# A change to a kernel

A Trainium2 kernel in raw Bass. Each change is traced through the code before it is run; then its result is given, and at the end why.

## The inputs

From the reference program:

~~~python
D_MODEL = 1024
BATCH = 1
SEQ = 512
DEPTH = 2
GRID_W = 64
N_MIXERS = 2
NA_HEADS = 16
NA_HEAD_DIM = D_MODEL // NA_HEADS
NA_KH = 8
NA_KW = 16
DA_HEADS = 8
DA_HEAD_DIM = D_MODEL // (2 * DA_HEADS)
Q_BLOCK = 128
T5_BUCKETS = 32
T5_MAX_DIST = 128
D_FF = 2816
CONV_WIDTH = 3
PLE_DIM = 256
N_NORMS = 5
N_A_LAYERS = (DEPTH + 1) // 2
N_B_LAYERS = DEPTH // 2
EPS = 1e-6
DEPTH_2 = 1
CHUNK = 64
HEAD_DIM = 64
N_MIX_HEADS = D_MODEL // HEAD_DIM
MLA_HEADS = N_MIX_HEADS // 4
RWKV_HEADS = (N_MIX_HEADS - MLA_HEADS) // 2
GDN_HEADS = N_MIX_HEADS - MLA_HEADS - RWKV_HEADS
RWKV_WIDTH = RWKV_HEADS * HEAD_DIM
MLA_WIDTH = MLA_HEADS * HEAD_DIM
GDN_WIDTH = GDN_HEADS * HEAD_DIM
MIX_WIDTH = RWKV_WIDTH + MLA_WIDTH + GDN_WIDTH
RWKV_DECAY_LORA = 64
RWKV_ICLR_LORA = 64
RWKV_GATE_LORA = 128
RWKV_GN_EPS = 64e-5
MLA_NOPE_DIM = 64
MLA_ROPE_DIM = 32
MLA_QK_DIM = MLA_NOPE_DIM + MLA_ROPE_DIM
MLA_V_DIM = HEAD_DIM
MLA_Q_LORA = 256
MLA_KV_LORA = 128
ROPE_BASE = 10000.0
def setup_inputs(seed=0):
    out = dict(first_inputs(seed))
    for name, value in second_inputs(seed + 1).items():
        if name != "x":
            out[name + "_2"] = value
    return out
def setup_inputs(seed=0):
    import zlib
    import numpy as np
    out = dict(_drawn_inputs(seed))
    spreads = {}
    factors = {'t5_table': 3.665,
     'ffn_conv_b': 3.503,
     'rwkv_w2_2': 8.0,
     'rwkv_a0_2': 8.0,
     'rwkv_k_k_2': 2.976,
     'rwkv_k_a_2': 2.774,
     'rwkv_gn_g_2': 8.0,
     'rwkv_gn_b_2': 53.357,
     'mla_q_norm_g_2': 8.0,
     'mla_w_uq_2': 2.777,
     'mla_kv_norm_g_2': 8.0,
     'mla_q_qk_g_2': 8.0,
     'mla_k_qk_g_2': 8.0,
     'gdn_o_norm_g_2': 7.171,
     'ln_ffn_g_2': 4.636,
     'rwkv_r_k_2': 2.807}
    for name, (base, spread) in spreads.items():
        noise = np.random.default_rng([zlib.crc32(name.encode()), seed]).standard_normal(out[name].shape)
        drawn = base * np.exp(spread * noise) if base else spread * noise
        out[name] = jnp.asarray(drawn.astype(out[name].dtype))
    for name, factor in factors.items():
        out[name] = (out[name] * factor).astype(out[name].dtype)
    return out
~~~

## The kernel

This version passes the check below. Parts that the changes do not touch are left out, as marked.

~~~python
import math
from collections import namedtuple
from contextlib import ExitStack
import numpy as np
import concourse.bass as bass
from concourse import mybir
F32 = mybir.dt.float32
F32R = mybir.dt.float32r
I32 = mybir.dt.int32
ALU = mybir.AluOpType
ACT = mybir.ActivationFunctionType
AX = mybir.AxisListType
LN_EXP = "natural_log_exp_and_others"
P = 128
S = 512
TT = S // P
# ... lines 17 to 33 left out
CHUNK = 64
NCH = S // CHUNK
MIX_T = 3
MLA_HEADS, MLA_QK, MLA_NOPE, MLA_ROPE = 4, 96, 64, 32
# ... lines 38 to 50 left out
    at = 0
# ... lines 52 to 63 left out
    at = 0
# ... lines 65 to 71 left out
def constants():
    c = np.zeros((P, N_CONSTS), np.float32)
    def put(name, a):
        at, n = CONSTS[name]
        c[:a.shape[0], at:at + a.shape[1]] = a
    i = np.arange(P)
    same = (i[:, None] // CHUNK) == (i[None, :] // CHUNK)
# ... lines 79 to 85 left out
    for lv in range(6):
# ... lines 87 to 98 left out
    pair = np.zeros((P, 3, P), np.float32)
# ... lines 100 to 107 left out
def mla_constants():
    c = np.zeros((P, N_MLA_CONSTS), np.float32)
    def put(name, a):
        at, n = MLA_CONSTS[name]
# ... lines 112 to 118 left out
    half = MLA_ROPE // 2
# ... lines 120 to 129 left out
class Program:
    def __init__(self, nc, ctx, dram):
        self.nc, self.dram = nc, dram
        self.sb = lambda name, shape, dt=F32: ctx.enter_context(nc.sbuf_tensor(name, shape, dt))
# ... lines 134 to 136 left out
        self.H = self.sb("H", [P, DT, S])
# ... lines 138 to 148 left out
    def c(self, name, rows=slice(0, P)):
        at, n = CONSTS[name]
        return self.const[rows, at:at + n]
    def p(self, name, j=0, rows=slice(0, P)):
        return self.par[rows, PARAMS[name] + j:PARAMS[name] + j + 1]
    def refill(self, sp, n, after=0):
# ... lines 155 to 167 left out
class Stage:
# ... lines 169 to 186 left out
    def ps(self, name, shape):
# ... lines 188 to 195 left out
        self.more = []
# ... lines 197 to 340 left out
def down_steps(eng, n, rhs, split, more=0, between=None):
# ... lines 342 to 573 left out
def neighborhood(k, st, sp_, banks, sb, rhs, out):
# ... lines 575 to 587 left out
    t_ps = banks[:, 5:7, :].rearrange("p h (n q) -> p (h n) q", q=P)
# ... lines 589 to 596 left out
    def slot(t, h):
        return 2 * (t % 2) + h
    def half(h):
        return slice(64 * h, 64 * h + 64)
# ... lines 601 to 889 left out
def differential(k, st, sp_, banks, sb, rhs, out, at, rhs_at):
# ... lines 891 to 908 left out
    heads = sb("heads", [P, 2, S])
# ... lines 910 to 914 left out
    t_ps = banks[:, 5, :].rearrange("p (t s) -> p t s", s=P)
# ... lines 916 to 935 left out
    def half(m):
        return slice(64 * m, 64 * m + 64)
# ... lines 938 to 1059 left out
    def vector(dve):
# ... lines 1061 to 1110 left out
        def heads_lo(h):
            dve.wait_ge(out_rounded, h + 1)
            dve.tensor_tensor(sp_.lo(out[h]), heads[:, h % 2, :], sp_.hi(out[h]).bitcast(F32), ALU.subtract).then_inc(out_split, 1)
# ... lines 1114 to 1148 left out
    def scalar(act):
# ... lines 1150 to 1158 left out
        def weights_out(n):
# ... lines 1160 to 1162 left out
            act.activation(wt[:, n % LAG_O, :, :], t_ps, ACT.Copy).then_inc(t_free, 1)
        def values_out(h):
# ... lines 1165 to 1167 left out
            act.activation(vt[:, :, :], t_ps, ACT.Copy).then_inc(t_free, 1)
# ... lines 1169 to 1176 left out
        def head_out(h):
# ... lines 1178 to 1181 left out
            act.activation(heads[:, h % 2, :], o_ps, ACT.Copy).then_inc(o_out, 1)
            act.wait_ge(o_out, h + 1)
            act.activation(sq[:, h % 2, :], heads[:, h % 2, :], ACT.Square).then_inc(squared, 1)
        def round_head(h):
            act.wait_ge(normed, h + 1)
            act.activation(sp_.hi(out[h]), heads[:, h % 2, :], ACT.Copy).then_inc(out_rounded, 1)
# ... lines 1188 to 1232 left out
    def lo_x(dve, j):
        dve.wait_ge(sp_.rhs_rounded, rhs_at + j + 1)
        dve.scalar_tensor_tensor(out=sp_.lo(rhs[j]), in0=k.X[:, j, :], scalar=k.p("g10", j), in1=sp_.hi(rhs[j]).bitcast(F32),
                                 op0=ALU.mult, op1=ALU.subtract).then_inc(sp_.rhs_split, 1)
# ... lines 1237 to 1242 left out
def layer_tail(k, st, sp_, banks, pt, sb, layer, wo_slot, one, two, att, nxt):
# ... lines 1244 to 1281 left out
    def slot(norm, j):
# ... lines 1283 to 1290 left out
    def tensor(pe):
        def weights(c):
            pe.wait_ge(k.chunk_split, g0 + c + 1)
        def wo(pe, j, first, end):
# ... lines 1295 to 1298 left out
            for b in range(first, end):
                mm = sp_.multiply(pe, banks[:, j % 4, :], WO + j, b, wo_slot[b], b == 0, b == DT - 1)
                if j == DT - 1 and b == 3:
                    for pair in range(3):
                        pe.wait_ge(s["wo_gathered"], pair + 1)
# ... lines 1304 to 1375 left out
        for pair in range(2):
            pe.wait_ge(s["out_gathered"], pair + 1)
# ... lines 1378 to 1382 left out
        for pair in range(2, 4):
            pe.wait_ge(s["out_gathered"], pair + 1)
# ... lines 1385 to 1407 left out
    def scalar(act):
# ... lines 1409 to 1422 left out
        def normed(norm, j):
            act.wait_ge(s["added"], DT * norm + j + 1)
            act.activation(sp_.hi(slot(norm, j)), k.X[:, j, :], ACT.Copy, scale=k.p(gains[norm][1], j)).then_inc(sp_.rhs_rounded, 1)
# ... lines 1426 to 1488 left out
    def vector(dve):
        def split_embedding(at, n):
            for b in range(PLE_T):
                dve.wait_ge(s["pt_rounded"], n + b + 1)
                dve.tensor_tensor(sp_.lo(at[b]), pt[:, b, :], sp_.hi(at[b]).bitcast(F32),
                                  ALU.subtract).then_inc(s["pt_split"], 1)
        def lo(norm, j):
            dve.wait_ge(sp_.rhs_rounded, RHS + (DT if norm == 0 else 2 * DT + FT) + j + 1)
            dve.scalar_tensor_tensor(out=sp_.lo(slot(norm, j)), in0=k.X[:, j, :], scalar=k.p(gains[norm][1], j),
                                     in1=sp_.hi(slot(norm, j)).bitcast(F32), op0=ALU.mult,
                                     op1=ALU.subtract).then_inc(sp_.rhs_split, 1)
# ... lines 1500 to 1545 left out
        def gather(pair):
            dve.wait_ge(s["out_squared"], 2 * pair + 2)
            dve.tensor_tensor(k.H[:, 2 * pair, :], k.H[:, 2 * pair, :], k.H[:, 2 * pair + 1, :], ALU.add).then_inc(s["out_gathered"], 1)
# ... lines 1549 to 1586 left out
def layers(k):
    with Stage(k, "l") as st:
# ... lines 1589 to 1597 left out
        def under(prefix, ctx):
            return lambda name, shape, dt=F32: ctx.enter_context(k.nc.sbuf_tensor(f"{prefix}_{name}", shape, dt))
# ... lines 1600 to 1641 left out
def mixer_inputs(k, pi, kr, bi, ki, pc, rows2, cols):
    order = in2_order()
    shifted = [c for c in range(IN_T) if order[c] not in (MISC, G_GATE, G_GATE + 1, G_GATE + 2, M_Q, M_Q + 1, M_KV)]
    with Stage(k, "in2") as st:
# ... lines 1646 to 1673 left out
        with k.nc.Block() as block:
# ... lines 1675 to 1678 left out
            def _(pe):
# ... lines 1680 to 1687 left out
                def key_sums(i):
                    pe.wait_ge(s["kk_squared"], i + 1)
                    pe.wait_ge(s["ln_done"], i) if i else pe.wait_ge(s["gates"], 2 * MIX_T)
                    pe.matmul(bank_a, k.c("heads"), sq, start=True, stop=True).then_inc(s["ss_done"], 1)
                def bonus_sums(i):
# ... lines 1693 to 1695 left out
                    pe.matmul(bank_c, k.c("heads"), pi[:, R_K + i, :], start=True, stop=True).then_inc(s["bs_done"], 1)
# ... lines 1697 to 1702 left out
                def delta_sums(n):
# ... lines 1704 to 1708 left out
                    pe.matmul(side[:, n % 2, :], k.c("heads"), sqs[n % 3], start=True, stop=True).then_inc(s["g_ss_done"], 1)
# ... lines 1710 to 1846 left out
            def _(dve):
# ... lines 1848 to 1873 left out
                def decays(i):
# ... lines 1875 to 1880 left out
                    dve.tensor_tensor(ld, cw, ld, ALU.subtract).then_inc(s["cum"], 1)
# ... lines 1882 to 1905 left out
                def decay_sums():
# ... lines 1907 to 1914 left out
                    dve.tensor_tensor(gl.rearrange("p (c l) -> p c l", l=CHUNK),
                                      g3[:, :, CHUNK - 1:CHUNK].broadcast_to([6, NCH, CHUNK]), g3, ALU.subtract).then_inc(s["gl_done"], 1)
# ... lines 1917 to 1950 left out
                dve.wait_ge(s["bank_free"], IN_T)
        k.g += IN_T
def chunk_operators(k, pi, bi, kr, ki, mt, n0, pc, el, rows, cols):
    U8 = 2 * TT
    LV = 5
    HALF = TT * CHUNK
    PAIRS = 2 * MIX_T
    with Stage(k, "ops") as st:
        slot = [k.H[:, j, :].rearrange("p (u m) -> p u m", m=CHUNK) for j in range(8)]
        A, T, U = slot[0:2], slot[2:4], slot[4:6]
        XT, M = slot[6], slot[7]
        ar = st.sb("ar", [P, 2, U8, 2, CHUNK])
        kx = st.sb("kx", [P, 2, U8, P])
        wu = st.sb("wu", [P, U8, P])
        di = st.sb("di", [P, NCH, CHUNK])
        akr = st.sb("akr", [P, 2, U8, 2, CHUNK])
        v_tok = st.sb("v_tok", [P, 2, TT, P])
        b_tok = st.sb("b_tok", [P, TT, P])
        ki_tok = st.sb("ki_tok", [P, TT, P])
# ... lines 1970 to 1984 stand in the diff
            if i == 0 and n < 6:
                n = (n + 4) % 6
            return SETUP[((0, 9, 20, 31, 42, 51)[i] + n) % 3]
        def key_bank(i, n):
            return SETUP[((18, 29, 40)[i] + n) % 3]
        def keys(i):
# ... lines 1991 to 1994 left out
            return el[:, i - MIX_T, :] if delta(i) else pc[:, i, :]
        def b_of(i):
            return v_tok[:, i % 2, :, :] if delta(i) else b_tok[:, :, :]
        def tiles(x):
            return x.rearrange("p (t s) -> p t s", s=P)
        def units(bk):
            return ps[:, bk, :].rearrange("p (t s) -> p t s", s=P)
        def compact(bk):
            return ps[:, bk, :].rearrange("p (u m) -> p u m", m=CHUNK)
        def half(h):
            return slice(64 * h, 64 * h + 64)
        def over(mask, n=U8):
            return mask.unsqueeze(1).broadcast_to([P, n, CHUNK])
        def level(lv):
            return k.c("levels")[:, lv * CHUNK:(lv + 1) * CHUNK]
        def chunk_of(t, c):
            return slice(t * P + c * CHUNK, t * P + c * CHUNK + CHUNK)
        with k.nc.Block() as block:
            @block.tensor
            def _(pe):
                def turn(src, bk, done):
                    for t in range(TT):
                        mm = pe.transpose(units(bk)[:, t, :], src(t), k.c("ident"))
                    mm.then_inc(s[done], 1)
                def by_keys(lhs, rhs, banks, cols):
                    for t in range(TT):
                        for pair in DIAG:
                            for h, c in pair:
                                mm = pe.matmul(ps[half(c), banks[h], t * cols:(t + 1) * cols], lhs(h, t, c), rhs(h, t, c), start=True, stop=True)
                    return mm
                def setup_rows(i):
# ... lines 2026 to 2028 left out
                    elif i == MIX_T + 1:
                        pe.wait_ge(s["ar_out"], 2 * MIX_T + 2)
                    else:
                        pe.wait_ge(s["a_out"], 2 * i)
                    pe.matmul(ps[:, bank(i, 0), :], bb, rows[1][64:70, :], start=True, stop=True).then_inc(s["bb_done"], 1)
                    if i < MIX_T + 2:
                        pe.wait_ge(s["key_out"], (3, 5)[i - MIX_T])
                    else:
                        pe.wait_ge(s["ar_out"], 2 * i - 1)
                    pe.matmul(ps[:, bank(i, 1), :], bb, rows[2][64:70, :], start=True, stop=True).then_inc(s["bb_done"], 1)
                def setup_tokens(i):
                    if delta(i):
# ... lines 2041 to 2043 left out
                        else:
                            pe.wait_ge(s["ar_out"], 2 * i)
# ... lines 2046 to 2055 left out
                    else:
                        if i == 0:
                            pe.wait_ge(s["a_out"], 2)
# ... lines 2059 to 2063 left out
                        if i == 0:
                            pe.wait_ge(s["ar_out"], 1)
# ... lines 2066 to 2068 left out
                def setup_a(i):
# ... lines 2070 to 2080 left out
                    by_keys(lambda h, t, c: kr[half(h), i % MIX_T, t, 0, c * CHUNK:(c + 1) * CHUNK],
                            lambda h, t, c: keys(i)[half(h), chunk_of(t, c)], (bank(i, n), bank(i, n + 1)), CHUNK).then_inc(s["a_ps"], 1)
                def setup_ar(i):
# ... lines 2084 to 2089 left out
                    pe.wait_ge(s["a_out"], 2 * i + 1)
                    by_keys(lambda h, t, c: keys(i)[half(h), chunk_of(t, c)],
                            lambda h, t, c: kr[half(h), i % MIX_T, t, :, c * CHUNK:(c + 1) * CHUNK], (bank(i, n), bank(i, n + 1)), P).then_inc(s["ar_ps"], 1)
                def setup_akr(i):
                    if i:
                        pe.wait_ge(s["a_out"], 2 * i + 2)
                        pe.wait_ge(s["ar_out"], 2 * i + 1)
                    else:
                        pe.wait_ge(s["ar_out"], 2)
                        pe.wait_ge(s["tok_out"], 1)
                    by_keys(lambda h, t, c: ki[half(h), i, chunk_of(t, c)],
                            lambda h, t, c: kr[half(h), i, t, :, c * CHUNK:(c + 1) * CHUNK], (bank(i, 6), bank(i, 7)), P).then_inc(s["akr_ps"], 1)
                def setup_x1(i):
                    pe.wait_ge(s["ar_out"], 2 * i + 2)
# ... lines 2104 to 2106 left out
                    for u in range(U8):
                        h, t = divmod(u, TT)
                        for c in range(2):
                            mm = pe.matmul(compact(bank(i, 8))[half(c), u, :], akr[half(c), i % 2, u, 0, :], v_tok[half(c), i % 2, t, half(h)],
                                           start=True, stop=True)
                    mm.then_inc(s["x1_ps"], 1)
                def setup_keys(i):
# ... lines 2114 to 2116 left out
                    else:
                        pe.wait_ge(s["a_out"], 2 * (i + 1) + 2)
                    turn(lambda t: keys(i)[:, t * P:t * P + P], key_bank(i, 0), "keys_turned")
                    pe.wait_ge(s["scaled"], 2 * i + 2)
                    if i == 2:
                        pe.wait_ge(s["ar_out"], 2 * (i + 1) + 1)
                    turn(lambda t: ki[:, i, t * P:t * P + P], key_bank(i, 1), "keys_turned")
                def finish_wu(i):
                    pe.wait_ge(s["u_out"], LV * (i + 1))
                    if not delta(i):
                        pe.wait_ge(s["x1_out"], i + 1)
                    if i:
                        pe.wait_ge(s["yn_out"], 2 * i)
                    for t in range(TT):
                        for h in range(2):
                            u = TT * h + t
                            for c in range(2):
                                mm = pe.matmul(units(F0 + h)[half(c), t, :], U[i % 2][half(c), u, :], kx[half(c), i % 2, u, :], start=True, stop=True)
                    mm.then_inc(s["wu_ps"], 1)
                def finish_qm(i):
                    pe.wait_ge(s["wu_out"], 2 * i + 2)
                    for t in range(TT):
                        for pair in DIAG:
                            for c, h in pair:
                                pe.matmul(ps[half(h), F0 + c, t * CHUNK:(t + 1) * CHUNK], wu[half(c), TT * h + t, 0:64], ar[half(c), i % 2, TT * h + t, 1, :],
                                          start=True, stop=True)
                    if not delta(i):
                        pe.wait_ge(s["key_out"], 2 * i + 1)
                    for t in range(TT):
                        for pair in DIAG:
                            for c, h in pair:
                                mm = pe.matmul(ps[half(h), F0 + c, HALF + t * 64:HALF + (t + 1) * 64], wu[half(c), TT * h + t, 0:64],
                                               b_of(i)[half(c), t, half(h)], start=True, stop=True)
                    mm.then_inc(s["qm_ps"], 1)
                def finish_yn(i):
# ... lines 2152 to 2155 left out
                    for t in range(TT):
                        for pair in DIAG:
                            if not delta(i):
                                for c, h in pair:
                                    pe.matmul(ps[half(h), F0 + c, t * CHUNK:(t + 1) * CHUNK], v_tok[half(c), i % 2, t, half(h)], akr[half(c), i % 2, TT * h + t, 1, :],
                                              start=True, stop=False)
                            for c, h in pair:
                                pe.matmul(ps[half(h), F0 + c, t * CHUNK:(t + 1) * CHUNK], wu[half(c), TT * h + t, 64:128], ar[half(c), i % 2, TT * h + t, 1, :],
                                          start=delta(i), stop=True)
                    for t in range(TT):
                        for pair in DIAG:
                            if not delta(i):
                                for c, h in pair:
                                    pe.matmul(ps[half(h), F0 + c, HALF + t * 64:HALF + (t + 1) * 64], ki_tok[half(c), t, half(h)], v_tok[half(c), i % 2, t, half(h)],
                                              start=True, stop=False)
                            for c, h in pair:
                                mm = pe.matmul(ps[half(h), F0 + c, HALF + t * 64:HALF + (t + 1) * 64], b_of(i)[half(c), t, half(h)], wu[half(c), TT * h + t, 64:128],
                                               start=delta(i), stop=True)
# ... lines 2174 to 2206 stand in the diff
                for i in range(PAIRS):
                    nxt = i + 1 < PAIRS
                    invert_x(i, 0)
                    if i:
                        finish_wu(i - 1)
                    else:
                        setup_akr(0)
                    invert_p(i, 0)
                    if i:
                        finish_qm(i - 1)
                    else:
                        setup_x1(0)
                    if nxt and delta(i + 1):
                        setup_rows(i + 1)
                    invert_x(i, 1)
                    if i:
                        finish_yn(i - 1)
                    invert_p(i, 1)
                    if nxt:
                        setup_tokens(i + 1)
                    invert_x(i, 2)
                    if nxt:
                        setup_a(i + 1)
                    invert_p(i, 2)
                    if nxt:
                        setup_ar(i + 1)
                    invert_x(i, 3)
                    if nxt and not delta(i + 1):
                        setup_akr(i + 1)
                    invert_p(i, 3)
                    invert_x(i, 4)
                    if nxt and not delta(i + 1):
                        setup_x1(i + 1)
                    invert_p(i, 4)
                    if not delta(i):
                        setup_keys(i)
                finish_wu(PAIRS - 1)
                finish_qm(PAIRS - 1)
                finish_yn(PAIRS - 1)
            @block.scalar
            def _(act):
# ... lines 2248 to 2250 left out
                def tokens(i):
# ... lines 2252 to 2256 left out
                    if i >= 2:
                        act.wait_ge(s["wu_ps"], i - 1)
                    act.wait_ge(s["turned"], 2 * i + 1)
                    act.activation(kx[:, i % 2, :, 0:64].rearrange("p (h t) d -> p t h d", h=2),
                                   units(bank(i, 0)).rearrange("p t (h d) -> p t h d", h=2), ACT.Copy).then_inc(s["tok_out"], 1)
# ... lines 2262 to 2264 left out
                    act.activation(v_tok[:, i % 2, :, :], units(bank(i, 1)), ACT.Copy).then_inc(s["tok_out"], 1)
                def x1(i):
                    act.wait_ge(s["x1_ps"], i + 1)
                    act.activation(kx[:, i % 2, :, 64:128], compact(bank(i, 8)), ACT.Copy).then_inc(s["x1_out"], 1)
                def keys_out(i):
# ... lines 2270 to 2272 left out
                    act.activation(b_of(i), units(key_bank(i, 0)), ACT.Copy).then_inc(s["key_out"], 1)
                    act.wait_ge(s["keys_turned"], 2 * i + 2)
                    act.activation(ki_tok[:, :, :], units(key_bank(i, 1)), ACT.Copy).then_inc(s["key_out"], 1)
                def wu_out(i):
                    act.wait_ge(s["wu_ps"], i + 1)
                    if i:
                        act.wait_ge(s["yn_ps"], i)
                    both = ps[:, F0:F1 + 1, :].rearrange("p h (t d) -> p (h t) d", d=P)
                    if delta(i):
                        act.activation(wu[:, :, 64:128], both[:, :, 64:128], ACT.Copy).then_inc(s["wu_out"], 1)
                        act.activation(wu[:, :, 0:64], both[:, :, 0:64], ACT.Copy, scale=-1.0).then_inc(s["wu_out"], 1)
                    else:
                        act.activation(wu[:, 0:TT, :], both[:, 0:TT, :], ACT.Copy, scale=-1.0).then_inc(s["wu_out"], 1)
                        act.activation(wu[:, TT:U8, :], both[:, TT:U8, :], ACT.Copy, scale=-1.0).then_inc(s["wu_out"], 1)
                def yn_out(i):
                    act.wait_ge(s["yn_ps"], i + 1)
                    two = ps[:, F0:F1 + 1, :]
                    act.activation(values(i).rearrange("p (t c l) -> p c t l", c=2, l=CHUNK),
                                   two[:, :, 0:HALF].rearrange("p c (t l) -> p c t l", l=CHUNK), ACT.Copy).then_inc(s["yn_out"], 1)
                    act.activation(n0[:, i, :, :].rearrange("p (t c) d -> p c t d", c=2),
                                   two[:, :, HALF:S].rearrange("p c (t d) -> p c t d", d=64), ACT.Copy).then_inc(s["yn_out"], 1)
                def xt_out(i, lv):
                    n = LV * i + lv
# ... lines 2296 to 2302 stand in the diff
                for i in range(PAIRS):
                    nxt = i + 1 < PAIRS
                    xt_out(i, 0)
                    if i:
                        wu_out(i - 1)
                    else:
                        x1(0)
                    if nxt and delta(i + 1):
                        queries(i + 1)
                    xt_out(i, 1)
# ... lines 2313 to 2316 left out
                    xt_out(i, 2)
                    xt_out(i, 3)
                    xt_out(i, 4)
# ... lines 2320 to 2323 left out
                wu_out(PAIRS - 1)
                yn_out(PAIRS - 1)
            @block.gpsimd
            def _(pool):
                def diagonal(i):
# ... lines 2329 to 2332 left out
                    pool.tensor_tensor(di[:, :, :], k.c("ident2").unsqueeze(1).broadcast_to([P, NCH, CHUNK]),
                                       end(i).unsqueeze(2).broadcast_to([P, NCH, CHUNK]), ALU.mult).then_inc(s["di_done"], 1)
                def decay_masks(i):
                    pool.wait_ge(s["exped"], 2 * (i - MIX_T) + 2)
                    pool.tensor_tensor(dec[:, :, :], dec[:, :, :], over(k.c("strict_low")), ALU.mult).then_inc(s["dmask"], 1)
                    pool.tensor_tensor(dect[:, :, :], dect[:, :, :], over(k.c("incl_up")), ALU.mult).then_inc(s["dmask"], 1)
# ... lines 2339 to 2345 left out
                def mask(i, lv):
                    n = LV * i + lv
                    if n:
                        pool.wait_ge(s["xt_ps"], n)
                    if lv == 0:
                        pool.wait_ge(s["a_out"], 2 * i + 2)
                    pool.tensor_tensor(M, A[i % 2], over(level(lv + 1)), ALU.mult).then_inc(s["masked"], 1)
# ... lines 2353 to 2370 left out
            def _(dve):
# ... lines 2372 to 2374 left out
                def delta_rows(i):
                    n = i - MIX_T
                    dve.wait_ge(s["bb_done"], 2 * n + 1)
                    dve.tensor_tensor(kr[:, n, :, 0, :], tiles(keys(i)), tiles(ps[:, bank(i, 0), :]), ALU.mult).then_inc(s["kb_out"], 1)
                    dve.wait_ge(s["bb_done"], 2 * n + 2)
                    dve.wait_ge(s["keys_turned"], 2 * n + 2)
                    dve.tensor_tensor(ki[:, n, :], pi[:, G_Q + n, :], ps[:, bank(i, 1), :], ALU.mult).then_inc(s["rows_out"], 1)
                    dve.tensor_copy(end(i), ps[:, bank(i, 1), CHUNK - 1:S:CHUNK]).then_inc(s["rows_out"], 1)
                def tokens(i):
# ... lines 2384 to 2387 left out
                    if n:
                        dve.wait_ge(s["a_out"], 2 * i)
                    dve.tensor_tensor(dec.rearrange("p (h t) l -> p h t l", h=2), row, spread(i, 0), ALU.subtract).then_inc(s["dif_done"], 1)
                    dve.wait_ge(s["dif_done"], n + 1)
                    if n:
                        dve.wait_ge(s["ar_out"], 2 * i)
# ... lines 2394 to 2396 left out
                    dve.wait_ge(s["wu_ps"], i - 1)
# ... lines 2398 to 2403 left out
                def a_out(i):
# ... lines 2405 to 2408 left out
                    if i >= 2:
                        dve.wait_ge(s["masked"], LV * (i - 1))
                    for h in range(2):
                        c = slice(TT * h, TT * h + TT)
                        dve.tensor_tensor(A[i % 2][:, c, :], ps[:, bank(i, n + h), 0:HALF].rearrange("p (t m) -> p t m", m=CHUNK),
                                          dec[:, c, :] if delta(i) else over(k.c("strict_low"), TT), ALU.mult).then_inc(s["a_out"], 1)
                def with_mask(i, src, dst, mask, done):
                    for h in range(2):
                        dve.tensor_tensor(dst[:, i % 2, TT * h:TT * h + TT, :, :], units(src[h]).rearrange("p t (k l) -> p t k l", k=2),
                                          mask.rearrange("p (k l) -> p k l", k=2).unsqueeze(1).broadcast_to([P, TT, 2, CHUNK]),
                                          ALU.mult).then_inc(s[done], 1)
                def ar_out(i):
# ... lines 2421 to 2423 left out
                    if delta(i):
                        dve.wait_ge(s["dmask"], 2 * (i - MIX_T) + 2)
                        for h in range(2):
                            c = slice(TT * h, TT * h + TT)
                            dve.tensor_tensor(ar[:, i % 2, c, :, :], units(bank(i, 7 + h)).rearrange("p t (k l) -> p t k l", k=2),
                                              dect[:, c, :].unsqueeze(2).broadcast_to([P, TT, 2, CHUNK]), ALU.mult).then_inc(s["ar_out"], 1)
                    else:
                        with_mask(i, (bank(i, 4), bank(i, 5)), ar, k.c("up0"), "ar_out")
                def akr_out(i):
                    dve.wait_ge(s["akr_ps"], i + 1)
                    if i >= 2:
# ... lines 2435 to 2463 stand in the diff
                        dve.wait_ge(s["scaled"], 2 * i + 2)
                        dve.wait_ge(s["keys_turned"], 2 * i + 1)
                    two = ps[:, F0:F1 + 1, :]
                    if delta(i):
                        dve.wait_ge(s["rows_out"], 2 * (i - MIX_T) + 1)
                        queries = ki[:, i - MIX_T, :].rearrange("p (t c l) -> p t c l", c=2, l=CHUNK)
                    else:
                        queries = kr[:, i, :, 1, :].rearrange("p t (c l) -> p t c l", c=2)
                    dve.tensor_tensor(keys(i).rearrange("p (t c l) -> p t c l", c=2, l=CHUNK),
                                      two[:, :, 0:HALF].rearrange("p c (t l) -> p t c l", l=CHUNK), queries, ALU.add).then_inc(s["q_out"], 1)
                    dve.wait_ge(s["di_done"], i + 1)
                    dve.tensor_tensor(mt[:, i, :, :].rearrange("p (t c) d -> p t c d", c=2),
                                      two[:, :, HALF:S].rearrange("p c (t d) -> p t c d", d=64),
                                      di[:, :, :].rearrange("p (t c) d -> p t c d", c=2), ALU.add).then_inc(s["mt_out"], 1)
                a_out(0)
                ar_out(0)
# ... lines 2480 to 2503 stand in the diff
                qm_out(PAIRS - 1)
                dve.wait_ge(s["mt_out"], PAIRS)
class Latent:
    def __init__(self, pi, bi, ki, kr, ms):
        flat = kr[:, :, :, :, :].rearrange("p a b c d -> p (a b c d)")
        self.uq = flat[:, 0:768].rearrange("p (b m) -> p b m", b=2)
        self.ukv = flat[:, 768:1280]
        self.mc = flat[:, 1280:1280 + N_MLA_CONSTS]
        at = 1280 + N_MLA_CONSTS
# ... lines 2513 to 2521 left out
    def c(self, name, rows=slice(0, P)):
        at, n = MLA_CONSTS[name]
        return self.mc[rows, at:at + n]
def recurrence(k, mt, n0, qt, y0, pi, la):
# ... lines 2526 to 2528 left out
    with Stage(k, "rec") as st:
        state = st.sb("state", [P, NCH, NP, CHUNK])
        s_ps = st.ps("s_ps", [P, 2, S])
        y_ps = st.ps("y_ps", [P, 2, S])
        ready, stepped, y_done, added = (st.sem(n) for n in ("ready", "stepped", "y_done", "added"))
        loaded, weights_loaded, squared, scaled, silued, gq_done, trig, chain, sin_done, summed = (st.sem(n) for n in (
            "loaded", "weights_loaded", "squared", "scaled", "silued", "gq_done", "trig", "chain", "sin_done", "summed"))
# ... lines 2536 to 2639 left out
def mixer_tail(k, pi, y, la):
    with Stage(k, "mt") as st:
# ... lines 2642 to 2661 left out
        s_ps, t_ps, o_ps = a[:, 0:2, :], a[:, 2:4, :], ms[:, 1:3, :]
# ... lines 2663 to 2669 left out
        with k.nc.Block() as block:
# ... lines 2671 to 2674 left out
            def _(pe):
                def var(w):
# ... lines 2677 to 2679 left out
                    pe.matmul(sc(w), k.c("heads"), sq[order[w]], start=True, stop=True).then_inc(s["var_done"], 1)
                def up(u):
                    pe.wait_ge(s["a_out"], u - 2)
# ... lines 2683 to 2688 left out
                def key_rope(u):
                    pe.wait_ge(s["a_out"], u - 2)
                    pe.matmul(va(u), la.c("rep" if u == 8 else "rot_rep", r32), misc, start=True, stop=True).then_inc(s["a_ps"], 1)
                def query_rope():
                    pe.wait_ge(s["a_out"], 8)
# ... lines 2694 to 2713 left out
                def out_a(m, part):
                    if part == 0:
                        if m >= 2:
                            pe.wait_ge(s["added"], m - 1)
                        else:
                            pe.wait_ge(s["a_out"], 11)
# ... lines 2720 to 2780 left out
                for n in range(MIX_T):
                    if n == 2:
                        pe.wait_ge(s["lat_ln"], 1)
                    pe.matmul(va(n), k.c("heads"), y[n], start=True, stop=True).then_inc(s["a_ps"], 1)
# ... lines 2785 to 2829 left out
            def _(act):
                def ln(w):
# ... lines 2832 to 2838 left out
                    if w == 6:
                        act.wait_ge(s["a_out"], 6)
                    elif w == 9:
                        act.wait_ge(s["a_out"], 8)
# ... lines 2843 to 2847 left out
                def head_square(n):
                    src = (q + key[0:2] + [misc])[n]
                    dst = nsq[n] if n < 5 else nsq[5][r32, :]
                    if n < 5:
                        act.wait_ge(s["a_out"], 3 + n + 1)
# ... lines 2853 to 2899 left out
                for w in range(3, 6):
                    act.wait_ge(s["a_out"], w - 2)
# ... lines 2902 to 2946 left out
            def _(dve):
                link = linker(dve, s["inverted"])
                def evacuate(u):
                    dve.wait_ge(s["a_ps"], u + 1)
                    dst = (q + key)[u - 3]
                    dve.tensor_tensor(dst, va(u), la.rs_q if u < 6 else la.rs_kv, ALU.mult).then_inc(s["a_out"], 1)
# ... lines 2953 to 2976 left out
                def strongest(n):
# ... lines 2978 to 2980 left out
                    dve.tensor_tensor(own, own, k.c("mla_mask").unsqueeze(1).broadcast_to([P, 2, P]), ALU.add).then_inc(s["masked"], 1)
                    dve.wait_ge(s["masked"], n + 1)
# ... lines 2983 to 2998 left out
                for n in range(MIX_T):
                    dve.wait_ge(s["a_ps"], n + 1)
                    dve.scalar_tensor_tensor(out=y[n], in0=va(n), scalar=-1.0 / 64, in1=y[n], op0=ALU.mult, op1=ALU.add).then_inc(s["a_out"], 1)
# ... lines 3002 to 3014 left out
                dve.scalar_tensor_tensor(out=t2[:, 0, :], in0=va(8), scalar=k.p("k_qk", 1), in1=cs, op0=ALU.mult, op1=ALU.mult).then_inc(s["a_out"], 1)
                dve.wait_ge(s["a_ps"], 10)
                dve.tensor_tensor(t2[:, 1, :], va(9), sn, ALU.mult).then_inc(s["a_out"], 1)
                dve.wait_ge(s["a_out"], 10)
# ... lines 3019 to 3024 left out
                dve.tensor_tensor(t2[:, 1, :], va(10), sn, ALU.mult).then_inc(s["a_out"], 1)
                dve.wait_ge(s["a_out"], 11)
# ... lines 3027 to 3041 left out
                for n in range(2 * TT):
# ... lines 3043 to 3052 left out
                    if n == TT + 1:
                        dve.wait_ge(sp_.rhs_rounded, 7)
                        dve.tensor_tensor(sp_.r_lo[:, 3, :], o_ps[:, 0, :], sp_.r_hi[:, 3, :].bitcast(F32), ALU.subtract).then_inc(sp_.rhs_split, 1)
                dve.wait_ge(sp_.rhs_rounded, 8)
                dve.tensor_tensor(sp_.r_lo[:, 4, :], o_ps[:, 1, :], sp_.r_hi[:, 4, :].bitcast(F32), ALU.subtract).then_inc(sp_.rhs_split, 1)
# ... lines 3058 to 3123 left out
def lay_out(i):
# ... lines 3125 to 3177 left out
    row = np.arange(GRID_H)[None, None, :, None]
# ... lines 3179 to 3185 left out
    half = T5_BUCKETS // 2
# ... lines 3187 to 3214 left out
~~~

## The check

Each version is built for the chip and then run in the instruction-level simulator with its race detector on. The run must end, and the outputs must be finite and agree with the reference within bounds. A version can fail by a data race, a semaphore race, a deadlock, NaN or inf, wrong values, a read of memory that it has not written, or a refusal by the build. The simulator fills memory that was never written with NaN and refuses most reads of bytes that still belong to an earlier tile.

## Change 1, to the kernel above

~~~diff
--- before.py
+++ after.py
@@ -1970,15 +1970,16 @@
         decays = akr[:, 1, :, :, :].rearrange("p u k l -> p (u k) l")
         dec, dect = decays[:, 0:U8, :], decays[:, U8:2 * U8, :]
         ps = st.ps("ps", [P, 8, S])
-        XT_B, P_B, PT_B = 0, 1, 2
+        XT_B, T_B, PT_B = 0, 1, 2
         SETUP = (3, 4, 7)
         F0, F1 = 5, 6
         names = ("turned", "tok_out", "keys_turned", "key_out", "a_ps", "a_out", "ar_ps", "ar_out", "akr_ps", "akr_out", "x1_ps", "x1_out", "masked",
-                 "t_init", "u_init", "chain", "xt_ps", "xt_out", "p_ps", "t_out", "pt_ps", "u_out", "wu_ps", "wu_out", "qm_ps",
+                 "u_init", "chain", "xt_ps", "xt_out", "t_ps", "t_out", "pt_ps", "u_out", "wu_ps", "wu_out", "qm_ps",
                  "q_out", "mt_out", "yn_ps", "yn_out", "row_ps", "dif_done", "clamped", "exped", "dmask", "scaled", "di_done",
                  "bb_done", "kb_out", "rows_out", "queries_out", "cols_out")
         s = {n: st.sem(n) for n in names}
         DIAG = ((0, 0), (1, 1)), ((0, 1), (1, 0))
+        QUADS = tuple((h, c) for h in range(2) for c in range(2))
         def delta(i):
             return i >= MIX_T
         def bank(i, n):
@@ -2174,33 +2175,34 @@
                     mm.then_inc(s["yn_ps"], 1)
                 def invert_x(i, lv):
                     n = LV * i + lv
-                    pe.wait_ge(s["masked"], n + 1)
                     if lv:
                         pe.wait_ge(s["u_out"], n)
                     else:
                         pe.wait_ge(s["u_init"], i + 1)
-                        if i:
-                            pe.wait_ge(s["xt_out"], n)
-                    for u in range(U8):
-                        for c in range(2):
-                            mm = pe.matmul(compact(XT_B)[half(c), u, :], M[half(c), u, :], U[i % 2][half(c), u, :], start=True, stop=True)
+                    if n:
+                        pe.wait_ge(s["t_out"], n)
+                    for t in range(TT):
+                        for h, c in QUADS:
+                            u = TT * h + t
+                            mm = pe.matmul(compact(T_B)[half(c ^ h), u, :], U[i % 2][half(c), u, :], k.c("ident2", half(c)), start=True, stop=True)
+                    mm.then_inc(s["t_ps"], 1)
+                    pe.wait_ge(s["masked"], n + 1)
+                    if n:
+                        pe.wait_ge(s["xt_out"], n)
+                    for t in range(TT):
+                        for h, c in QUADS:
+                            u = TT * h + t
+                            mm = pe.matmul(compact(XT_B)[half(c ^ h), u, :], M[half(c), u, :], U[i % 2][half(c), u, :], start=True, stop=True)
                     mm.then_inc(s["xt_ps"], 1)
                 def invert_p(i, lv):
                     n = LV * i + lv
                     pe.wait_ge(s["xt_out"], n + 1)
-                    if lv:
-                        pe.wait_ge(s["t_out"], 4 * i + lv)
-                    else:
-                        pe.wait_ge(s["t_init"], i + 1)
-                    for u in range(U8):
-                        for c in range(2):
-                            mm = pe.matmul(compact(PT_B)[half(c), u, :], T[i % 2][half(c), u, :], XT[half(c), u, :], start=True, stop=True)
+                    pe.wait_ge(s["t_out"], n + 1)
+                    for t in range(TT):
+                        for h, c in QUADS:
+                            u = TT * h + t
+                            mm = pe.matmul(compact(PT_B)[half(c), u, :], T[i % 2][half(c ^ h), u, :], XT[half(c ^ h), u, :], start=True, stop=True)
                     mm.then_inc(s["pt_ps"], 1)
-                    if lv < LV - 1:
-                        for u in range(U8):
-                            for c in range(2):
-                                mm = pe.matmul(compact(P_B)[half(c), u, :], XT[half(c), u, :], T[i % 2][half(c), u, :], start=True, stop=True)
-                        mm.then_inc(s["p_ps"], 1)
                 setup_a(0)
                 setup_ar(0)
                 setup_tokens(0)
@@ -2296,7 +2298,6 @@
                     act.wait_ge(s["xt_ps"], n + 1)
                     if n:
                         act.wait_ge(s["pt_ps"], n)
-                        act.wait_ge(s["p_ps"], 4 * i + lv)
                     act.activation(XT, compact(XT_B), ACT.Copy).then_inc(s["xt_out"], 1)
                 act.preload_act_table_set(LN_EXP)
                 tokens(0)
@@ -2435,29 +2436,25 @@
                         dve.wait_ge(s["yn_ps"], i - 1)
                     with_mask(i, (bank(i, 6), bank(i, 7)), akr, k.c("up1"), "akr_out")
                 def init(i):
-                    dve.wait_ge(s["a_out"], 2 * i + 2)
+                    dve.wait_ge(s["ar_out"], 2 * i + 2)
                     if i >= 2:
                         dve.wait_ge(s["wu_ps"], i - 1)
-                        dve.wait_ge(s["pt_ps"], LV * (i - 1))
-                    dve.tensor_tensor(T[i % 2], A[i % 2], over(level(0)), ALU.mult).then_inc(s["chain"], 1)
-                    dve.wait_ge(s["ar_out"], 2 * i + 2)
+                        dve.wait_ge(s["t_ps"], LV * (i - 1))
                     if delta(i):
                         dve.tensor_tensor(U[i % 2], ar[:, i % 2, :, 0, :], over(k.c("up0")[:, 0:CHUNK]), ALU.mult).then_inc(s["chain"], 1)
-                    chained = i + max(i - MIX_T, 0)
-                    dve.wait_ge(s["chain"], chained + 1)
-                    dve.tensor_tensor(T[i % 2], over(k.c("ident2")), T[i % 2], ALU.subtract).then_inc(s["t_init"], 1)
-                    if delta(i):
-                        dve.wait_ge(s["chain"], chained + 2)
+                        dve.wait_ge(s["chain"], i - MIX_T + 1)
                     dve.tensor_tensor(U[i % 2], over(k.c("ident2")), U[i % 2] if delta(i) else ar[:, i % 2, :, 0, :], ALU.subtract).then_inc(s["u_init"], 1)
+                def turned_out(i, lv):
+                    n = LV * i + lv
+                    dve.wait_ge(s["t_ps"], n + 1)
+                    if n:
+                        dve.wait_ge(s["pt_ps"], n)
+                    dve.tensor_copy(T[i % 2], compact(T_B)).then_inc(s["t_out"], 1)
                 def update(i, lv):
                     n = LV * i + lv
                     dve.wait_ge(s["pt_ps"], n + 1)
                     dve.wait_ge(s["u_out"], n) if lv else dve.wait_ge(s["u_init"], i + 1)
                     dve.tensor_tensor(U[i % 2], U[i % 2], compact(PT_B), ALU.subtract).then_inc(s["u_out"], 1)
-                    if lv < LV - 1:
-                        dve.wait_ge(s["p_ps"], 4 * i + lv + 1)
-                        dve.wait_ge(s["t_out"], 4 * i + lv) if lv else dve.wait_ge(s["t_init"], i + 1)
-                        dve.tensor_tensor(T[i % 2], T[i % 2], compact(P_B), ALU.subtract).then_inc(s["t_out"], 1)
                 def qm_out(i):
                     dve.wait_ge(s["qm_ps"], i + 1)
                     if not delta(i):
@@ -2480,24 +2477,29 @@
                 init(0)
                 for i in range(PAIRS):
                     nxt = i + 1 < PAIRS
+                    turned_out(i, 0)
                     if i == 0:
                         akr_out(0)
                     update(i, 0)
+                    turned_out(i, 1)
                     if i:
                         qm_out(i - 1)
                     if nxt and delta(i + 1):
                         delta_rows(i + 1)
                     update(i, 1)
+                    turned_out(i, 2)
                     if nxt and delta(i + 1):
                         tokens(i + 1)
                     if nxt:
                         a_out(i + 1)
                     update(i, 2)
+                    turned_out(i, 3)
                     if nxt:
                         ar_out(i + 1)
                         if not delta(i + 1):
                             akr_out(i + 1)
                     update(i, 3)
+                    turned_out(i, 4)
                     if nxt:
                         init(i + 1)
                     update(i, 4)
~~~

### Trace

1. Hunks in order.
   - Names: bank 1 becomes T_B instead of P_B; semaphores `t_init` and `p_ps` go, `t_ps` arrives; `QUADS` = (0,0),(0,1),(1,0),(1,1) as (h, c).
   - `invert_x`: a new group of 16 matmuls turns U into bank 1; the XT group writes bank 0 at `half(c ^ h)`; waits are rearranged.
   - `invert_p`: reads T and XT at `half(c ^ h)` and writes bank 2 at `half(c)`; the P group is gone.
   - `xt_out`: the `p_ps` wait is gone.
   - `init`: no longer builds T; waits on `ar_out`, `wu_ps`, `t_ps`; `chain` counts only delta pairs.
   - `turned_out`: new DVE copy of bank 1 to `T[i % 2]`. `update`: loses the T half.
   - DVE loop: five `turned_out` calls per pair.

2. Is the algebra kept? A matmul gives lhsT.T @ rhs. The new group gives U.T @ I = U.T, which is T. XT = M.T @ U. The last group gives T.T @ XT = U @ M.T @ U, subtracted from U. With T = U.T this is the transpose of T - T M T, the old update. For h = 1, T and XT both sit in the swapped half, and `invert_p` reads both at `half(c ^ h)` and writes `half(c)`. U keeps its layout, so `finish_wu` reads what it expects. Values close.

3. Is `k.c("ident2", half(c))` legal? `c(self, name, rows)` slices the rows; "ident2" is broadcast elsewhere over [P, n, CHUNK], so it is 64 columns wide with a value on all 128 partitions. lhsT `U[half(c), u, :]` is [64, 64] on the same partitions, and both operands are SBUF. The output is 64 columns at start partition 0 or 64. The copy reads PSUM and writes SBUF on DVE, one tensor input. Legal.

4. Are all bytes of the banks written? u = 4h + t covers 0 to 7. For h = 0 the halves are 0, 1; for h = 1 they are 1, 0. Each u gets both halves once, 8 x 64 = 512 columns. Every matmul has start=True and nothing accumulates, so clearing bits of the bank harms nothing. Closed.

5. Counts of the new chain. n = 0: PE waits `u_init` 1, turns, `t_ps` = 1; DVE `turned_out(0,0)` waits 1, gives `t_out` = 1. `invert_p(0,0)` waits `xt_out` 1 and `t_out` 1. n = 7 (i = 1, lv = 2): PE waits `u_out` 7, `t_out` 7, later `masked` 8 and `xt_out` 7; DVE waits `t_ps` 8 and `pt_ps` 7. n = 29: `t_out` 29, then `pt_ps` 30. Bank 1 is rewritten only after `t_out` n; `T[i % 2]` only after `pt_ps` n. XT in SBUF is rewritten after `pt_ps` n, which now covers all its readers. Closed.

6. Is bank 2 free at a pair's start? `init(i)` precedes `update(i - 1, 4)`, so `u_init` does not cover it. PE runs `finish_wu(i - 1)` before `invert_p(i, 0)`, with `pe.wait_ge(s["u_out"], LV * (i + 1))` for that pair, and so the last read of bank 2 is over. Closed.

7. Is U safe? `init(i)` for i = 2 waits `wu_ps` 1 and `t_ps` 5; `finish_wu(0)` follows all level matmuls of pair 0 on PE, which complete in order. `update` waits `pt_ps` n + 1, issued after both groups that read U. `chain`: i = 3 waits 1, i = 5 waits 3; one increment per delta pair. `init` no longer reads A, so dropping `a_out` loses nothing. Closed.

8. Deadlock? `turned_out(0,0)` stands before `akr_out(0)`; its PE group stands ahead of `setup_akr(0)` and needs only `u_init` 1. `turned_out(i,1)` stands before `qm_out(i - 1)`: PE needs `u_out` from `update(i, 0)`, and the printed `setup_rows` waits are already met. `turned_out(i,3)` stands before `ar_out(i + 1)`; `setup_ar` needs `a_out` 2(i+1)+1, given before `update(i, 2)`. `turned_out(i,4)` stands after `ar_out(i + 1)`, which `setup_akr(i + 1)` needs. No cycle in the printed lines; some waits of the setup functions are left out.

9. Do the PE matmuls conflict among themselves? The row tile follows the partitions of lhsT and rhs, the column tile those of the output. At t = 0 in `compact(T_B)[half(c ^ h), u, :]`:
   - (0,0): rows 0-63, out 0-63, bank 1.
   - (0,1): rows 64-127, out 64-127, bank 1.
   - (1,0): rows 0-63, out 64-127, bank 1.
   - (1,1): rows 64-127, out 0-63, bank 1.
   The second and third come from different row tiles and write partitions 64-127 of the same bank, back to back, with no wait between. The fourth and the next t's first do the same at 0-63.

10. Does in-order issue on PE protect this? The Trainium skill's TensorE page says matmuls on different row groups run concurrently, starting about 4 ns apart though finishing in order. Its PSUM page says two TensorE writes from different row tiles of one tiling mode into one bank × quadrant raise PSUM_COLLISION, and leaves synchronisation to software. Different columns (u = 0 and u = 4) do not help, since the conflict is per bank × quadrant. No semaphore stands between the 16 matmuls; the only increment is on the last.

11. Was it so before? Old groups wrote `half(c)` from rows `half(c)`: row tile 0 only ever met partitions 0-63, row tile 1 only 64-127, so quadrants were disjoint. Other crossing code separates banks by row tile: `by_keys` reads `half(h)` and writes `banks[h]`; `finish_qm` reads `half(c)` and writes `F0 + c`. The change is the first printed place where both row tiles share a bank and quadrant with no wait between.

12. The same test on the other groups. XT into bank 0 has the identical pattern. `invert_p`: rows `half(c ^ h)`, out `half(c)`, bank 2. (0,1) is rows 64-127 to out 64-127; (1,0) is rows 64-127 to out 0-63; (1,1) is rows 0-63 to out 64-127. Partitions 0-63 thus get row tile 0 at (0,0) and row tile 1 at (1,0), again unordered. All three groups conflict.

13. Weighing. Algebra, coverage, semaphore counts and order between engines close. The fault is in the first `invert_x(0, 0)`, before any output: PE writes from row tiles 0 and 1 to one PSUM bank and the same quadrants with nothing ordering them. It occurs on every level. The remaining doubt is whether the detector flags two writes of one engine at disjoint columns. The forecast is a PSUM bank conflict in bank 1, reported as a data race.

Verdict before the run: it fails with a data race (chance of passing: 14 in 100).

### Result

The version failed with a data race.

~~~text
PsumBankConflict: PSUM bank conflict (core 0): PE WRITE(ops_ps) and the earlier PE WRITE(ops_ps) both use PSUM bank 1, partitions 64-95, and nothing orders them: the earlier instruction is PE instruction #6821 and engine PE is only synchronized with PE instructions through #6811. PSUM collision: two Tensor Engine matmuls from different row tiles (stationary operands at SBUF partitions 64 and 0, tiling mode 64x64) write the same PSUM bank quadrant (partitions 64-127 and 64-127) without ordering. The PE array runs different row tiles of one tiling mode concurrently; on trn2 this is NRT error 1004 (PSUM_COLLISION) at 4 or more fp32 columns per matmul and silently wrong sums at 1-2 columns.
Prior Instruction I-10657 :  PE Matmult out=[dt.float32@ops_ps_set+262656:[[4096, 64], [1, 64]]] in=[dt.float32@const_set+170496:[[2624, 64], [1, 64]], dt.float32@H_set+264192:[[4096, 64], [1, 64]]] start_tensor_calc=True stop_tensor_calc=True tile_size=(64, 64) tile_position=(64, 64) 
Current Instruction I-10658 :  PE Matmult out=[dt.float32@ops_ps_set+262912:[[4096, 64], [1, 64]]] in=[dt.float32@const_set+2560:[[2624, 64], [1, 64]], dt.float32@H_set+2304:[[4096, 64], [1, 64]]] start_tensor_calc=True stop_tensor_calc=True tile_size=(64, 64) tile_position=(0, 64) 
~~~

## Trying a fix

Step 9: I-10657 is (0,1), offset 262656, `u` = 0, position (64, 64); I-10658 is (1,0), offset 262912, `u` = 4, position (0, 64). #6821 exceeds #6811. With no bank spare, each row tile must keep its own partitions, also in step 12's groups.

~~~diff
--- before.py
+++ after.py
@@ -2185,5 +2185,5 @@
                         for h, c in QUADS:
                             u = TT * h + t
-                            mm = pe.matmul(compact(T_B)[half(c ^ h), u, :], U[i % 2][half(c), u, :], k.c("ident2", half(c)), start=True, stop=True)
+                            mm = pe.matmul(compact(T_B)[half(c), u, :], U[i % 2][half(c), u, :], k.c("ident2", half(c)), start=True, stop=True)
                     mm.then_inc(s["t_ps"], 1)
                     pe.wait_ge(s["masked"], n + 1)
@@ -2193,5 +2193,5 @@
                         for h, c in QUADS:
                             u = TT * h + t
-                            mm = pe.matmul(compact(XT_B)[half(c ^ h), u, :], M[half(c), u, :], U[i % 2][half(c), u, :], start=True, stop=True)
+                            mm = pe.matmul(compact(XT_B)[half(c), u, :], M[half(c), u, :], U[i % 2][half(c), u, :], start=True, stop=True)
                     mm.then_inc(s["xt_ps"], 1)
                 def invert_p(i, lv):
@@ -2202,5 +2202,5 @@
                         for h, c in QUADS:
                             u = TT * h + t
-                            mm = pe.matmul(compact(PT_B)[half(c), u, :], T[i % 2][half(c ^ h), u, :], XT[half(c ^ h), u, :], start=True, stop=True)
+                            mm = pe.matmul(compact(PT_B)[half(c), u, :], T[i % 2][half(c), u, :], XT[half(c), u, :], start=True, stop=True)
                     mm.then_inc(s["pt_ps"], 1)
                 setup_a(0)
~~~

Rows `half(c)` now write partitions `half(c)` in all three groups, so the two row tiles share no quadrant. T and XT lie where `invert_p` reads them, and T still comes from turning U. Coverage and every semaphore count stay. The remaining risk is a fault hidden behind the first: the new place of `turned_out` before `tokens(i + 1)` and `ar_out(i + 1)` may meet a left-out wait. The printed waits show no cycle, so a pass is likely. Chance of passing: 88 in 100.

The patched version passed the check.

The pass confirms that own halves for each row tile remove the reported conflict. The XT and PT lines were not run alone, nor was the patched version run on a chip. The patch cures the fault, keeps the turning of U and gives up the crossed halves. "each row tile must keep its own partitions" is too strong: separate banks also serve, as `banks[h]` in `by_keys` shows, and so does an ordering between the two writes. No other printed group shows the slip; the left-out lines cannot be judged.

## Why change 1 failed

The deciding rule is that different row tiles of one tiling mode may not write one bank and quadrant unordered. It stands in the message and in the Trainium skill's PSUM page. Finishing in order is no protection, since row tiles run concurrently.

A chip is harmed too: at 64 columns the skill page and the message both give error 1004.

The trace in hindsight. Steps 9, 10 and 12 decided it and hold.

The result settles step 13's doubt: the detector does flag two writes of one engine at disjoint columns, here 0-63 and 256-319 of the bank.

Step 12's further conflicts, XT in bank 0 and PT in bank 2, follow from the same rule but were not reported, as the simulator stopped first. The patched version has neither.

Step 8 rested partly on left-out setup waits and passed over `turned_out(i, 2)`. The patched version keeps the order of the DVE calls and every wait of the change, and its run ended, so that order does not deadlock.

To carry over. When a change lets matmuls on 64-row halves write the opposite output half, list row half, output half and bank for each matmul in issue order. Two row halves of one tiling mode must not meet in one bank and quadrant without ordering, even at different columns.
